# A change to a kernel

A Trainium2 kernel in raw Bass. Each change is traced through the code before it is run; then its result is given, and at the end why.

## The inputs

From the reference program:

~~~python
D_MODEL = 1024
BATCH = 1
SEQ = 1024
DEPTH = 1
DEC_BATCH = 8
DEC_SEQ = 4
PAST_LEN = 8192
PAGE_SIZE = 128
DN_HEADS = 4
DN_DK = 128
DN_DV = 128
DN_CONV = 4
DN_CHUNK = 64
GLA_HEADS = 4
GLA_DK = 64
GLA_DV = 128
GLA_GATE_RANK = 16
GLA_TAU = 16.0
GLA_CHUNK = 64
CONF_DIM = 512
CONF_WIDTH = 31
N_EXPERTS = 64
TOP_K = 8
N_GROUPS = 8
TOPK_GROUPS = 4
EXPERT_FF = 256
SHARED_FF = 256
ROUTE_SCALE = 2.5
MOE_BLOCK = 128
N_BRANCH = 3
BRANCH_DIM = 512
EPS = 1e-6
DN_QK = DN_HEADS * DN_DK
DN_V = DN_HEADS * DN_DV
DN_CONV_CH = 2 * DN_QK + DN_V
GLA_QK = GLA_HEADS * GLA_DK
GLA_V = GLA_HEADS * GLA_DV
IN_SIZES = (DN_CONV_CH, DN_V, DN_HEADS, DN_HEADS, GLA_QK, GLA_QK, GLA_V, GLA_V, GLA_GATE_RANK, 2 * CONF_DIM, N_BRANCH * D_MODEL)
IN_TOTAL = DN_CONV_CH + DN_V + 2 * DN_HEADS + 2 * GLA_QK + 2 * GLA_V + GLA_GATE_RANK + 2 * CONF_DIM + N_BRANCH * D_MODEL
kernel_name = "hybrid_deltanet_gla_conformer_moe_step"
F32 = jnp.float32
~~~

The reference program's inputs, by name, type and shape:

~~~text
x_prompt: float32 [1, 1024, 1024]
x_sample: float32 [8, 4, 1024]
state_delta: float32 [1, 8, 4, 128, 128]
state_delta_conv: float32 [1, 8, 3, 1536]
state_gla: float32 [1, 8, 4, 64, 128]
state_conv: float32 [1, 8, 30, 512]
c_prompt: float32 [1, 1024]
c_sample: float32 [8, 1024]
ada_w: float32 [1, 1024, 6144]
ada_b: float32 [1, 6144]
norm_mix_w: float32 [1, 1024]
w_in: float32 [1, 1024, 7704]
dn_conv_w: float32 [1, 4, 1536]
dn_A_log: float32 [1, 4]
dn_dt_bias: float32 [1, 4]
dn_norm_w: float32 [1, 128]
gla_gate_w: float32 [1, 16, 256]
gla_gate_b: float32 [1, 256]
gla_norm_w: float32 [1, 128]
conf_dw_w: float32 [1, 31, 512]
conf_dw_b: float32 [1, 512]
conf_ln_w: float32 [1, 512]
conf_ln_b: float32 [1, 512]
w_branch: float32 [1, 3, 512, 1024]
w_out: float32 [1, 1024, 1024]
norm_ffn_w: float32 [1, 1024]
router_w: float32 [1, 1024, 64]
router_bias: float32 [1, 64]
exp_w_gate: float32 [1, 64, 1024, 256]
exp_w_up: float32 [1, 64, 1024, 256]
exp_w_down: float32 [1, 64, 256, 1024]
sh_w_gate: float32 [1, 1024, 256]
sh_w_up: float32 [1, 1024, 256]
sh_w_down: float32 [1, 256, 1024]
final_norm_w: float32 [1024]
~~~

## The kernel

This version passes the check below. Parts that the changes do not touch are left out, as marked.

~~~python
from contextlib import ExitStack
import concourse.bass as bass
from concourse import mybir
F32 = mybir.dt.float32
ACT = mybir.ActivationFunctionType
ALU = mybir.AluOpType
AX = mybir.AxisListType
P = 128
D = 1024
KT = D // P
SEQ = 1024
SB, SL = 8, 4
NS = SB * SL
T = SEQ + NS
# ... lines 15 to 24 left out
E_N, FF = 64, 256
# ... lines 26 to 35 left out
WORK = 17920
class Area:
    def __init__(self, ap):
        self.ap, self.at, self.size = ap, 0, ap.shape[1]
    def take(self, *shape):
        n = 1
        for s in shape:
            n *= s
        piece = self.ap[:, self.at:self.at + n]
        self.at += n
        assert self.at <= self.size, (self.at, self.size)
        if len(shape) == 1:
            return piece
        names = "abcd"[:len(shape)]
        return piece.rearrange(f"p ({' '.join(names)}) -> p {' '.join(names)}", **dict(zip(names, shape)))
class Steps:
    def __init__(self, eng, sem):
        self.eng, self.sem, self.n, self.base = eng, sem, 0, 0
    def loop(self, i, per):
        self.base, self.first, self.per = self.n + i * per, self.n, per
        self.n = 0
    def end(self, count):
        assert self.n == self.per, (self.n, self.per)
        self.n, self.base = self.first + self.per * count, 0
    def done(self, ins):
        ins.then_inc(self.sem, 1)
        self.n += 1
    def wait(self):
        self.eng.wait_ge(self.sem, self.base + self.n)
    def __call__(self, ins):
        self.done(ins)
        self.wait()
def chunks(ap):
    return ap.rearrange("p (c w) -> p c w", c=NCH)
def wait_before_addressed(eng, sem, value, passed):
    eng.wait_ge(sem, value)
    eng.sem_inc(passed, 1)
def bcast(ap, *shape):
    return ap.to_broadcast([ap.shape[0], *shape])
def samples(ap):
    return ap[:, SEQ:T].rearrange("p (s l) -> p s l", l=SL)
class Core:
    def __init__(self, nc, ctx, a):
        self.nc, self.ctx, self.a = nc, ctx, a
# ... lines 80 to 89 stand in the diff
        self.causal = sb("causal", C)
        self.causal_s = sb("causal_s", NS)
        self.inseq = sb("inseq", SB)
        self.carry = sb("carry", T)
        self.pick = sb("pick", 3 * H, P)
        self.pick8 = sb("pick8", 8, P)
        self.unit8 = sb("unit8", 8, 8)
        self.prm = sb("prm", P)
        self.mod = sb("mod", 6 * KT, NSEQ)
        self.ps = ctx.enter_context(nc.psum_tensor("ps", [P, 8, 512], F32))
    def sem(self, name):
        self.sems.append(self.nc.alloc_semaphore(name))
        return self.sems[-1]
    def fresh_semaphores(self):
        self.nc.all_engine_barrier()
        self.nc.clear_and_free_semaphores(self.sems)
        self.nc.all_engine_barrier()
        self.sems = []
    def column(self, name, n=0):
        return self.prm[:, PRM[name] + n:PRM[name] + n + 1]
def setup(k):
    nc, a, ps = k.nc, k.a, k.ps
    w = Area(k.work[:, :])
    xin = w.take(9, D)
    prm_in = w.take(P)
    cin = w.take(D)
    csl = w.take(D)
    cT = w.take(KT, NSEQ)
    AW = 512
    NR = 3
    NB = 6 * D // AW
    ring = k.oT[:, :, :].rearrange("p a b -> p (a b)")[:, 0:NR * KT * AW].rearrange("p (s k n) -> p s k n", s=NR, k=KT)
    mod_rows = w.take(6 * D)
    x_loaded, prm_loaded, c_loaded = k.sem("x_loaded"), k.sem("prm_loaded"), k.sem("c_loaded")
    ada_loaded = [k.sem(f"ada_loaded{s}") for s in range(NR)]
# ... lines 125 to 132 left out
    with nc.Block() as block:
        @block.sync
        def _(sp):
# ... lines 136 to 143 left out
            for s in range(NR):
                sp.dma_start(ring[:, s], ada[:, :, s * AW:(s + 1) * AW]).then_inc(ada_loaded[s], 16)
            sp.dma_start(xin[:, 0:8, :], a["x_prompt"][0].rearrange("(t p) d -> p t d", p=P)).then_inc(x_loaded, 16)
            sp.dma_start(xin[0:NS, 8, :], a["x_sample"].rearrange("s l d -> (s l) d")).then_inc(x_loaded, 16)
            with sp.Fori(0, NB // NR - 1) as i:
                for s in range(NR):
                    sp.wait_ge(mod_done, i * NR + (s + 1))
                    sp.dma_start(ring[:, s], ada[:, :, bass.ds((i + 1) * (NR * AW) + s * AW, AW)])\
                      .then_inc(ada_loaded[s], 16)
        @block.gpsimd
        def _(g):
            st = Steps(g, pool_step)
# ... lines 156 to 214 left out
        def _(pe):
# ... lines 216 to 224 left out
            def mod_block(b, slot, times):
# ... lines 226 to 228 left out
                for j in range(KT):
                    ins = pe.matmul(ps[0:NSEQ, 4 + b % 2, :], cT[:, j, :], ring[:, slot, j, :], start=(j == 0), stop=(j == KT - 1))
# ... lines 231 to 244 left out
            for t in range(9):
                n = P if t < 8 else NS
                for half in range(2):
                    if t:
                        pe.wait_ge(x_copied if half else x_copied_v, t)
                    for j in range(4):
                        ins = pe.transpose(ps[:, 2 + half, j * P:j * P + n],
                                           xin[0:n, t, (4 * half + j) * P:(4 * half + j + 1) * P],
# ... lines 253 to 255 left out
        def _(v):
            st = Steps(v, dstep)
# ... lines 258 to 274 left out
def norm(k, tag, slot, first_loads):
    nc, ps = k.nc, k.ps
    w = Area(k.work[:, :])
# ... lines 278 to 281 left out
    with nc.Block() as block:
# ... lines 283 to 286 left out
        def _(act):
# ... lines 288 to 293 left out
            for j in range(KT):
                act.wait_ge(normed, j + 1)
                act.activation(k.hT[:, j, 0:SEQ], k.hT[:, j, 0:SEQ], ACT.Identity, scale=k.mod[:, (slot + 1) * KT + j, 0:1],
# ... lines 297 to 306 left out
        def _(v):
            st = Steps(v, dstep)
            v.wait_ge(summed, KT)
            v.tensor_scalar(chunks(rstd), ps[:, 0:NCH, 0:CW], 1.0 / D, EPS, ALU.mult, ALU.add).then_inc(scaled, 1)
            v.wait_ge(rooted, 1)
            st(v.reciprocal(rstd[:, :], rstd[:, :]))
            for j in range(KT):
                v.tensor_tensor(k.hT[:, j, :], k.xT[:, j, :], rstd[:, :], ALU.mult).then_inc(normed, 1)
            v.wait_ge(normed, KT)
            scale = k.mod[:, (slot + 1) * KT:(slot + 2) * KT, 1:NSEQ]
            s = k.hT[:, :, SEQ:T].rearrange("p k (s l) -> p k s l", l=SL)
            st(v.tensor_tensor(s, s, bcast(scale.unsqueeze(3), KT, SB, SL), ALU.mult))
            v.tensor_tensor(s, s, bcast(k.mod[:, slot * KT:(slot + 1) * KT, 1:NSEQ].unsqueeze(3), KT, SB, SL), ALU.add)
def delta_project(k):
    nc, a, ps = k.nc, k.a, k.ps
    w = Area(k.work[:, :])
# ... lines 323 to 326 left out
    spare = Area(k.oT[:, 4:12, :].rearrange("p a b -> p (a b)"))
    ring = spare.take(2, KT, 256)
# ... lines 329 to 332 left out
    before = spare.take(DNC, SB, DNK)
    prev_in = w.take(D + 512)
# ... lines 335 to 347 left out
    def first_loads(sp):
        for s in range(2):
            sp.dma_start(ring[:, s], win[:, :, s * 256:(s + 1) * 256]).then_inc(w_loaded[s], 16)
# ... lines 351 to 353 left out
    with nc.Block() as block:
        @block.sync
        def _(sp):
            with sp.Fori(0, (NBQ + NBZ) // 2 - 1) as i:
                for s in range(2):
                    sp.wait_ge(filled[1], i * 2 + (s + 1))
                    sp.dma_start(ring[:, s], win[:, :, bass.ds(i * 512 + (2 + s) * 256, 256)]).then_inc(w_loaded[s], 16)
# ... lines 361 to 366 left out
        def _(pe):
# ... lines 368 to 372 left out
            def block_of(i, s, b):
                pe.wait_ge(w_loaded[s], (i + 1) * 16)
                for u in range(2):
                    pe.wait_ge(emptied[u], b + 1)
                    for c in range(NCH):
                        for j in range(KT):
                            ins = pe.matmul(ps[:, 3 * u + c, 0:CW], ring[:, s, j, u * P:(u + 1) * P],
                                            k.hT[:, j, c * CW:(c + 1) * CW], start=(j == 0), stop=(j == KT - 1))
# ... lines 381 to 394 left out
        def _(act):
            st = Steps(act, astep)
            act.sem_inc(silu_done, 2)
# ... lines 398 to 400 left out
            with act.Fori(0, NBQ) as i:
                for u in range(2):
# ... lines 403 to 405 left out
                    act.activation(cs[:, u, :, 0:DNK], before[:, bass.ds(i * 2 + u, 1), :, :].rearrange("p a s r -> p (a s) r"), ACT.Copy)
                    act.activation(cs[:, u, :, DNK:], ps[:, 3 * u + 2, CW - NS:CW].rearrange("p (s l) -> p s l", l=SL),
                                   ACT.Copy).then_inc(emptied[u], 1)
                for u in range(2):
                    wait_before_addressed(act, conv_done[u], i + 2, act_passed)
                    act.activation(k.qkv[:, bass.ds(i * 2 + u, 1), :].rearrange("p a t -> p (a t)"), acc[:, u, :], ACT.Silu)\
# ... lines 412 to 421 left out
        def _(v):
            st = Steps(v, dstep)
# ... lines 424 to 426 left out
            for u in range(2):
                v.sem_inc(conv_done[u], 1)
            with v.Fori(0, NBQ) as i:
                st.loop(i, 2 * DNK)
                for u in range(2):
                    v.wait_ge(emptied[u], i + 2)
                    v.wait_ge(silu_done, i * 2 + (u + 1))
                    for tap in range(DNK + 1):
                        f = taps[:, bass.ds(i * 2 + (tap * DNC + u), 1)]
                        x, y = cin[:, u, tap:tap + SEQ], acc[:, u, 0:SEQ]
                        xs, ys = cs[:, u, :, tap:tap + SL], samples(acc[:, u, :])
                        if tap == 0:
                            v.tensor_copy(tails[:, bass.ds(i * 2 + u, 1), 0:DNK].rearrange("p a r -> p (a r)"), cin[:, u, SEQ:SEQ + DNK])
                            v.tensor_copy(tails[:, bass.ds(i * 2 + u, 1), DNK:].rearrange("p a (s r) -> p (a s) r", r=DNK), cs[:, u, :, SL:])
# ... lines 441 to 453 left out
OUTS = [("y_prompt", (1, SEQ, D)), ("y_sample", (SB, SL, D)),
# ... lines 455 to 458 left out
def delta_rows(k):
    nc, a, ps = k.nc, k.a, k.ps
    w = Area(k.work[:, k.work_after_qkv:])
    k.rows, k.rows8 = w.take(T), w.take(T)
    k.delta_area = w
    t = Area(k.oT[:, 4:12, :].rearrange("p a b -> p (a b)"))
# ... lines 465 to 473 left out
    with nc.Block() as block:
# ... lines 475 to 486 left out
        def _(pe):
# ... lines 488 to 494 left out
            for c in range(NCH):
                for j in range(KT):
                    ins = pe.matmul(ps[0:80, c, 0:CW], wsm[:, j, :], k.hT[:, j, c * CW:(c + 1) * CW],
# ... lines 498 to 500 left out
        def _(act):
            st = Steps(act, astep)
# ... lines 503 to 520 left out
        def _(v):
            st = Steps(v, dstep)
# ... lines 523 to 540 left out
def delta_rule(k):
    nc, a, ps = k.nc, k.a, k.ps
    w = k.delta_area
    t = Area(k.oT[:, 4:12, :].rearrange("p a b -> p (a b)"))
# ... lines 545 to 553 left out
    dec, AT, MT, P1, vb, kbe, kd, nwT, vn, qe, S = ([take(C) for _ in range(H)] for _ in range(11))
# ... lines 555 to 574 left out
    def columns(i):
        return bass.ds(i * C, C) if not isinstance(i, int) or i < NC else slice(SEQ, T)
    with nc.Block() as block:
# ... lines 578 to 630 left out
        def _(pe):
# ... lines 632 to 663 left out
            for half in range(2):
                for h in range(H):
                    pe.wait_ge(vexp_ready, h + 1)
                    pe.wait_ge(v_drained, at.v(e + 1 + half, h) + H)
                    pe.matmul(bankv(h)[:, :], kd[h][0:NS, :], k.qkv[0:NS, H + h, half * 512:(half + 1) * 512],
# ... lines 669 to 700 left out
        def _(act):
            act.sem_inc(s_drained, H)
# ... lines 703 to 766 left out
        def _(v):
            st = Steps(v, dstep)
# ... lines 769 to 793 left out
            for half in range(2):
                for h in range(H):
                    v.wait_ge(v_filled, at.v(e + 2 + half, h))
                    for b in range(4):
                        bb = 4 * half + b
# ... lines 799 to 816 left out
def gated_norm(k, tag, src, dst, weight, area, first_loads=None):
    nc, ps = k.nc, k.ps
# ... lines 819 to 822 left out
    with nc.Block() as block:
# ... lines 824 to 852 left out
        def _(v):
            st = Steps(v, dstep)
# ... lines 855 to 865 left out
def gla_project(k):
    nc, a, ps = k.nc, k.a, k.ps
    w = Area(k.work[:, :])
# ... lines 869 to 873 left out
    ring = Area(k.work[:, 8 * T:k.work_after_qkv]).take(2, KT, 256)
# ... lines 875 to 880 left out
    with nc.Block() as block:
        @block.sync
        def _(sp):
            sp.dma_start(gw[64:80, :], a["gla_gate_w"][0]).then_inc(gw_loaded, 16)
            for b in range(NB):
# ... lines 886 to 888 left out
                sp.dma_start(ring[:, b % 2], win[:, :, c0:c0 + 256]).then_inc(w_loaded[b % 2], 16)
        @block.tensor
        def _(pe):
            for b in range(NB):
                pe.wait_ge(w_loaded[b % 2], 16 * (b // 2 + 1))
                for u in range(2):
# ... lines 895 to 897 left out
                    for c in range(NCH):
                        for j in range(KT):
                            ins = pe.matmul(ps[:, 3 * u + c, 0:CW], ring[:, b % 2, j, u * P:(u + 1) * P],
                                            k.hT[:, j, c * CW:(c + 1) * CW], start=(j == 0), stop=(j == KT - 1))
# ... lines 902 to 911 left out
        def _(act):
            st = Steps(act, astep)
# ... lines 914 to 930 left out
        def _(v):
            st = Steps(v, dstep)
# ... lines 933 to 941 left out
def gla_rule(k):
    nc, a, ps = k.nc, k.a, k.ps
    w = Area(k.work[:, 8 * T:])
    t = Area(k.oT[:, 10:12, :].rearrange("p a b -> p (a b)"))
    pick_w, carry_w = Area(k.pick[:, :, :].rearrange("p a b -> p (a b)")), Area(k.carry[:, :])
# ... lines 947 to 953 left out
    S = [carry_w.take(2, P) for _ in range(2)]
# ... lines 955 to 967 left out
    def columns(i):
        return bass.ds(i * C, C) if not isinstance(i, int) or i < NC else slice(SEQ, T)
    def level_bank(h, n):
        return ps[0:n, 2 * (h % 2):2 * (h % 2) + 2, :].rearrange("p a b -> p (a b)")
    with nc.Block() as block:
# ... lines 973 to 993 left out
        def _(pe):
# ... lines 995 to 1022 left out
            for n in range(2 * H):
                h, half = divmod(n, 2)
# ... lines 1025 to 1027 left out
                pe.matmul(ps[0:GDK, 6, :], kdv[p][0:NS, 0, GDK * hh:GDK * hh + GDK],
                          vexp[h][0:NS, half * 512:(half + 1) * 512], start=True, stop=True).then_inc(S_filled, 1)
# ... lines 1030 to 1044 left out
        def _(act):
            act.sem_inc(T_drained, 2)
            act.sem_inc(O_drained, 1)
# ... lines 1048 to 1115 left out
        def _(v):
            v.sem_inc(L_drained, 2)
# ... lines 1118 to 1158 left out
            for n in range(2 * H):
                h, half = divmod(n, 2)
                v.wait_ge(S_filled, NC + n + 1)
                for b in range(4):
                    bb = 4 * half + b
# ... lines 1164 to 1180 left out
def conformer_and_merge(k):
    nc, a, ps = k.nc, k.a, k.ps
    w = Area(k.work[:, :])
# ... lines 1184 to 1186 left out
    cin, cs, before = w.take(CFK + T), w.take(SB, CFK + SL), w.take(CFC, SB * CFK)
    taps, tails, last = w.take(CFK + 1, CFC), w.take(CFC, CFK + NS), w.take(CFC * P)
    norm_w = Area(k.work[:, once:w.at])
# ... lines 1190 to 1192 left out
    first = Area(k.work[:, once:])
    prev_in, taps_in = first.take(2, CFC * P), first.take(P)
    assert first.at <= CFK + T + SB * (CFK + SL)
# ... lines 1196 to 1210 left out
    k.out_ring = Area(k.oT[:, 0:4, :].rearrange("p a b -> p (a b)")).take(2, KT, 256)
    k.out_loaded = [k.sem(f"po_w_loaded{s}") for s in range(2)]
    def load_merge(sp, q, m, n):
        s = q % 2
        sp.dma_start(ring_g[:, s], win[:, :, bass.ds(m * P + (COL["br"] + n * D), P)]).then_inc(w_loaded[s], 16)
        sp.dma_start(ring_v[:, s, 0:4], wb[n][:, :, bass.ds(m * P, P)]).then_inc(w_loaded[s], 16)
    def load_item(sp, q):
# ... lines 1218 to 1221 left out
        for ring, c0 in ((ring_g, CFC * P), (ring_v, 0)):
            c0 += COL["conf"] + x * P
            sp.dma_start(ring[:, q % 2], win[:, :, c0:c0 + P]).then_inc(w_loaded[q % 2], 16)
# ... lines 1225 to 1231 left out
    gated_norm(k, "gn", k.gla[:, 4:8, :], k.oT[:, 4:8, :], k.column("gla_norm_w"), Area(k.work[:, 0:4 * T]), first_loads)
    with nc.Block() as block:
# ... lines 1234 to 1255 left out
        def _(pe):
            def gate(s, wait_drained):
                if wait_drained is not None:
                    pe.wait_ge(sig_done, wait_drained)
                for c in range(NCH):
                    for j in range(KT):
                        ins = pe.matmul(ps[:, c, 0:CW], ring_g[:, s, j, :], k.hT[:, j, c * CW:(c + 1) * CW],
# ... lines 1263 to 1279 left out
            for q, (kind, x, n) in enumerate(ITEMS):
                pe.wait_ge(w_loaded[q % 2], 32 * (q // 2 + 1))
                gate(q % 2, q or None)
                value(q % 2, q or None, k.hT[:, :, :] if kind == "glu" else k.oT[:, 4 * n:4 * n + 4, :], KT if kind == "glu" else 4)
# ... lines 1284 to 1343 left out
        def _(v):
            st = Steps(v, dstep)
            def merge_item(s, q, out, start):
                v.wait_ge(v_filled, q + 1)
                v.wait_ge(sig_done, q + 1)
                if start:
                    v.tensor_tensor(chunks(out), ps[:, 3:6, 0:CW], chunks(sig[:, s, :]), ALU.mult).then_inc(v_drained, 1)
                    v.wait_ge(v_drained, q + 1)
                    v.sem_inc(item_done, 1)
# ... lines 1353 to 1362 left out
            for q, (kind, x, n) in enumerate(ITEMS):
                if kind == "merge":
                    merge_item(q % 2, q, k.merged[:, x, :], n == 0)
                else:
# ... lines 1367 to 1371 left out
                    v.sem_inc(item_done, 1)
# ... lines 1373 to 1406 left out
            with v.Fori(0, KT // 2 - 1) as i:
                for s in range(2):
                    merge_item(s, i * 2 + (NI + 2 + s), k.merged[:, bass.ds(i * 2 + (2 + s), 1), :].rearrange("p a t -> p (a t)"), False)
# ... lines 1410 to 1422 left out
def project_out(k):
    nc, ps = k.nc, k.ps
    w = Area(k.work[:, KT * T:])
    ring, w_loaded = k.out_ring, k.out_loaded
    k.gate_tmp = w.take(KT, SB, SL)
    filled, drained = k.sem("po_filled"), k.sem("po_drained")
    with nc.Block() as block:
        @block.sync
        def _(sp):
            for b in range(2, 4):
                sp.wait_ge(filled, 2 * (b - 1))
                load_out(k, sp, b)
        @block.tensor
        def _(pe):
            for m in range(KT):
                b, u = divmod(m, 2)
                pe.wait_ge(w_loaded[b % 2], 16 * (b // 2 + 1))
                if m >= 2:
                    pe.wait_ge(drained, m - 1)
                for c in range(NCH):
                    for j in range(KT):
                        ins = pe.matmul(ps[:, 3 * u + c, 0:CW], ring[:, b % 2, j, u * P:(u + 1) * P],
                                        k.merged[:, j, c * CW:(c + 1) * CW], start=(j == 0), stop=(j == KT - 1))
                ins.then_inc(filled, 1)
        @block.vector
        def _(v):
            for m in range(KT):
                v.wait_ge(filled, m + 1)
                add_gated(v, k, m, 2, ps[:, 3 * (m % 2):3 * (m % 2) + 3, :]).then_inc(drained, 1)
            v.wait_ge(drained, KT)
            for m in range(KT):
                s = samples(k.xT[:, m, :])
                v.tensor_tensor(s, s, k.gate_tmp[:, m], ALU.add)
NT = 9
NG, TOPG, EG, TOPK = 8, 4, 8, 8
# ... lines 1458 to 1471 stand in the diff
    k.expert_tab = w.take(NBLK).bitcast(mybir.dt.int32)
    k.offset_tab = w.take(NBLK).bitcast(mybir.dt.int32)
    k.end_tab = w.take(E_N).bitcast(mybir.dt.int32)
    k.moe_rest = w.at
    k.u_rows = k.nc.dram_tensor("u_rows", (ROWS, D), F32, kind="Internal").ap()
    k.y_rows = k.nc.dram_tensor("y_rows", (ROWS, D), F32, kind="Internal").ap()
def route(k):
    nc, a, ps = k.nc, k.a, k.ps
    w = Area(k.ring[:, 0:2 * SLOT])
    gates = w.take(NT, E_N)
    rw, bias, brow = w.take(KT, E_N), w.take(E_N), w.take(E_N)
    s, sb, msk, sel = w.take(NT, E_N), w.take(NT, E_N), w.take(NT, E_N), w.take(NT, E_N)
    top2, grp = w.take(NT * NG, 8), w.take(NT, NG)
    gt, eq, before = w.take(NT, NG, NG), w.take(NT, NG, NG), w.take(NG, NG)
    rank, pen, top8, total = w.take(NT, NG), w.take(NT, NG), w.take(NT, 8), w.take(NT)
    prefix, cnt = w.take(NT + 1, E_N), w.take(E_N)
    nblk, bend, steps_row = w.take(E_N), w.take(E_N), w.take(E_N)
    place, slots, slot_gate = w.take(NT, E_N), w.take(NT, TOPK), w.take(NT, TOPK)
    slot_i, blk_i, lane_i = (w.take(NT, TOPK).bitcast(mybir.dt.int32) for _ in range(3))
    blk, lane = w.take(NT, TOPK), w.take(NT, TOPK)
    iota_i, iota_f = w.take(NBLK).bitcast(mybir.dt.int32), w.take(NBLK)
    tok_i, tok, empty = w.take(NT + 1).bitcast(mybir.dt.int32), w.take(NT + 1), w.take(NBLK)
    column, passed_end = w.take(2), w.take(NBLK)
# ... lines 1495 to 1501 stand in the diff
    logits_T = big[0:E_N, 0:T]
    at_lane, at_blk = [], []
    for place_w in (Area(big), Area(tw.take(PW))):
        at_lane.append(place_w.take(TOPK, P))
        at_blk.append(place_w.take(TOPK, 2, NBLK))
    sw = Area(k.ring[:, 2 * SLOT:3 * SLOT])
    wg, wu, wd = sw.take(KT, FF), sw.take(KT, FF), sw.take(2, D)
    zero = at_blk[1].rearrange("p s g n -> p (s g n)")[:, 0:D]
    names = ("logits_copied", "router_loaded", "shared_loaded", "logits", "scored", "bias_ready", "zeroed", "zeros_stored",
             "u_turned", "u_drained", "u_stored0", "u_stored1", "sh_filled", "sh_drained", "sh_hid_ready", "sel_ready", "counted",
             "column_ready", "column_turned", "steps_ready", "stepped", "lanes_ready", "placed", "route_step",
             "route_pool_step", "iota_ready", "token_ready", "quartered", "spread_ready")
    q = {n: k.sem("rt_" + n) for n in names}
    SH = [(n, f) for f in range(2) for n in "gu"] + [("d", m) for m in range(KT)]
    def first_loads(sp):
        sp.dma_start(rw[:, :, :], a["router_w"][0].rearrange("(k p) e -> p k e", p=P)).then_inc(q["router_loaded"], 16)
        sp.dma_start(brow[0:1, :], a["router_bias"]).then_inc(q["router_loaded"], 16)
    norm(k, "ffn", 3, first_loads)
    with nc.Block() as block:
        @block.sync
        def _(sp):
            sp.dma_start(wg[:, :, :], a["sh_w_gate"][0].rearrange("(k p) f -> p k f", p=P)).then_inc(q["shared_loaded"], 16)
            sp.dma_start(wu[:, :, :], a["sh_w_up"][0].rearrange("(k p) f -> p k f", p=P)).then_inc(q["shared_loaded"], 16)
            sp.dma_start(wd[:, :, :], a["sh_w_down"][0].rearrange("(k p) d -> p k d", p=P)).then_inc(q["shared_loaded"], 16)
            sp.wait_ge(q["zeroed"], 1)
            for t in range(8):
                sp.dma_start(k.y_rows[t * P:(t + 1) * P, :], zero[:, :]).then_inc(q["zeros_stored"], 16)
            sp.dma_start(k.y_rows[SEQ:T, :], zero[0:NS, :]).then_inc(q["zeros_stored"], 16)
            for rows_of in (k.y_rows, k.u_rows):
                sp.dma_start(rows_of[T:ROWS, :], zero[:, :]).then_inc(q["zeros_stored"], 16)
            for t in range(NT):
                n = tokens_of(t)
                sp.wait_ge(q["u_drained"], 2 * t + 2)
                sp.dma_start(k.u_rows[t * P:t * P + n, :], rows[0:n, t % 2, :]).then_inc(q[f"u_stored{t % 2}"], 16)
            sp.wait_ge(q["zeros_stored"], 16 * 11)
            sp.wait_ge(q["u_stored0"], 80)
            sp.wait_ge(q["u_stored1"], 64)
        @block.gpsimd
        def _(g):
            st = Steps(g, q["route_pool_step"])
            g.memset(zero[:, :], 0.0).then_inc(q["zeroed"], 1)
            g.iota(iota_i[:, :], pattern=[[1, NBLK]], base=0, channel_multiplier=0)
            g.iota(tok_i[:, 0:NT], pattern=[[P, NT]], base=1, channel_multiplier=1)
            g.iota(tok_i[:, NT:NT + 1], pattern=[[0, 1]], base=T + 1, channel_multiplier=1)
# ... lines 1546 to 1548 left out
            st(g.memset(steps_row[0:1, :], float(SLOT)))
            g.sem_inc(q["spread_ready"], 1)
            g.tensor_copy(iota_f[:, :], iota_i[:, :])
            g.tensor_copy(tok[:, :], tok_i[:, :])
            g.memset(steps_row[0:1, NW - 1:E_N:NW], float(-(NW - 1) * SLOT)).then_inc(q["iota_ready"], 1)
# ... lines 1554 to 1557 left out
        def _(pe):
            pe.wait_ge(q["router_loaded"], 32)
            for c in range(NCH):
                for j in range(KT):
                    ins = pe.matmul(ps[0:E_N, c, 0:CW], rw[:, j, :], k.hT[:, j, c * CW:(c + 1) * CW], start=(j == 0), stop=(j == KT - 1))
# ... lines 1563 to 1570 left out
            for t in range(NT):
                n = tokens_of(t)
                for half in range(2):
                    if t >= 2:
                        pe.wait_ge(q["u_drained"], 2 * (t - 2) + half + 1)
                    for j in range(4):
                        ins = pe.transpose(ps[0:n, 2 * (t % 2) + half, j * P:(j + 1) * P],
                                           k.hT[:, 4 * half + j, t * P:t * P + n], k.ident[:, :])
                    ins.then_inc(q["u_turned"], 1)
            pe.wait_ge(q["shared_loaded"], 48)
            for i, (kind, x) in enumerate(SH):
# ... lines 1582 to 1588 left out
                for c in range(NCH):
                    cc = slice(c * CW, (c + 1) * CW)
                    if kind in "gu":
                        ww = wg if kind == "g" else wu
                        for j in range(KT):
                            ins = pe.matmul(out[:, c, :], ww[:, j, x * P:(x + 1) * P], k.hT[:, j, cc],
# ... lines 1595 to 1633 left out
        def _(act):
# ... lines 1635 to 1641 left out
            for t in range(NT):
                n = tokens_of(t)
                for half in range(2):
                    act.wait_ge(q["u_turned"], 2 * t + half + 1)
                    if t >= 2:
                        act.wait_ge(q[f"u_stored{t % 2}"], 16 * (t // 2))
                    r = rows[0:n, t % 2, :].rearrange("p (g j c) -> p g c j", g=4, j=KT)[:, 2 * half:2 * half + 2]
                    act.activation(r, ps[0:n, 2 * (t % 2) + half, :].rearrange("p (g c j) -> p g c j", g=2, j=KT),
                                   ACT.Copy).then_inc(q["u_drained"], 1)
            for i, (kind, x) in enumerate(SH):
# ... lines 1652 to 1654 left out
                dst = {"g": sg, "u": su}[kind] if kind in "gu" else k.hT[:, x, :]
# ... lines 1656 to 1658 left out
        def _(v):
            st = Steps(v, q["route_step"])
# ... lines 1661 to 1665 left out
            st(v.tensor_tensor(sb[:, :, :], s[:, :, :], bcast(bias.unsqueeze(1), NT, E_N), ALU.add))
            for t in range(NT):
                for g in range(NG):
                    ins = v.max(top2[:, t * NG + g, :], sb[:, t, g * EG:(g + 1) * EG])
# ... lines 1670 to 1679 left out
            st(v.tensor_tensor(msk.rearrange("p t (g e) -> p t g e", g=NG), sb.rearrange("p t (g e) -> p t g e", g=NG),
# ... lines 1681 to 1693 left out
            v.sem_inc(q["sel_ready"], 1)
# ... lines 1695 to 1712 left out
            v.sem_inc(q["column_ready"], 1)
# ... lines 1714 to 1720 left out
            st(v.tensor_copy(lane[:, :, :], lane_i[:, :, :]))
            for t in range(0, NT, 3):
                st(v.tensor_tensor(match[:, :, :, :], bcast(slots[:, t:t + 3, :].unsqueeze(3), 3, TOPK, E_N),
                                   bcast(place[:, t:t + 3, :].unsqueeze(2), 3, TOPK, E_N), ALU.is_equal))
                st(v.tensor_tensor(match[:, :, :, :], match[:, :, :, :], bcast(gates[:, t:t + 3, :].unsqueeze(2), 3, TOPK, E_N), ALU.mult))
                st(v.tensor_reduce(slot_gate[:, t:t + 3, :], match[:, :, :, :], AX.X, ALU.add))
            v.wait_ge(q["column_turned"], 1)
            st(v.tensor_copy(column[0:E_N, :], ps[0:E_N, 7, 0:2]))
            st(v.tensor_copy(k.end_tab[0:1, :], bend[0:1, :]))
            v.tensor_scalar(passed_end[0:E_N, :], iota_f[0:E_N, :], column[0:E_N, 0:1], None, ALU.is_ge).then_inc(q["steps_ready"], 1)
            v.wait_ge(q["zeros_stored"], 16 * 11)
            for t in range(NT):
                if t >= 2:
                    v.wait_ge(q["placed"], t - 1)
                lanes, blks = at_lane[t % 2], at_blk[t % 2]
                v.tensor_tensor(lanes[:, :, :], bcast(lane[:, t, :].unsqueeze(2), TOPK, P), bcast(iota_f[:, 0:P].unsqueeze(1), TOPK, P), ALU.is_equal)
                st(v.tensor_tensor(blks[:, :, 0, :], bcast(blk[:, t, :].unsqueeze(2), TOPK, NBLK), bcast(iota_f.unsqueeze(1), TOPK, NBLK), ALU.is_equal))
                v.tensor_tensor(blks[:, :, 1, :], blks[:, :, 0, :], bcast(slot_gate[:, t, :].unsqueeze(2), TOPK, NBLK), ALU.mult)
                st(v.tensor_scalar(blks[:, :, 0, :], blks[:, :, 0, :], tok[:, t:t + 1], None, ALU.mult))
                v.sem_inc(q["lanes_ready"], 1)
            v.wait_ge(q["stepped"], 1)
            v.tensor_copy(k.expert_tab[0:1, :], ps[0:1, 7, 0:NBLK])
            v.tensor_copy(k.offset_tab[0:1, :], ps[0:1, 7, NBLK:2 * NBLK])
            v.wait_ge(q["placed"], NT)
            st(v.tensor_scalar(empty[:, :], ps[:, 6, 0:NBLK], 0.0, tok[:, NT:NT + 1], ALU.is_equal, ALU.mult))
            v.scalar_tensor_tensor(k.token_idx[:, :], ps[:, 6, 0:NBLK], -1.0, empty[:, :], ALU.add, ALU.add)
            v.scalar_tensor_tensor(token_f[:, :], ps[:, 6, 0:NBLK], -1.0, empty[:, :], ALU.add, ALU.add)
            st(v.tensor_copy(k.token_gate[:, :], ps[:, 6, NBLK:2 * NBLK]))
            v.sem_inc(q["token_ready"], 1)
            v.wait_ge(q["spread_ready"], 1)
            st(v.tensor_scalar(quarter_i[:, :], quarter_i[:, :], 5, None, ALU.arith_shift_right))
            st(v.tensor_copy(quarter[:, :], quarter_i[:, :]))
            v.wait_ge(q["quartered"], 1)
            for x in range(4):
                v.tensor_scalar(k.quarter_idx[:, :, x], ps[:, 6 + x // 2, (x % 2) * NBLK:(x % 2 + 1) * NBLK], 4.0, quarter[:, 0:1],
# ... lines 1756 to 1762 stand in the diff
    idx_in, idx_out = w.take(4, 2).bitcast(mybir.dt.int32), w.take(2).bitcast(mybir.dt.int32)
    u_quarters = k.u_rows.rearrange("t (g c) -> (t g) c", g=4)
    DOWN = 2 * KT * FF
# ... lines 1766 to 1772 stand in the diff
    idx_in_ready, idx_out_ready, passed, sp_passed = (k.sem("ex_" + x) for x in ("idx_in_ready", "idx_out_ready", "passed", "sp_passed"))
    def over_ranges(eng, run):
        total = eng.value_load(k.end_tab[0:1, E_N - 1:E_N], min_val=1, max_val=NBLK)
        run(*RANGES[0])
        for first, last in RANGES[1:]:
            with eng.If(total > first):
                run(first, last)
    with nc.Block() as block:
        @block.sync
        def _(sp):
            def load(e, s):
                w_s = k.ring[:, s * SLOT:(s + 1) * SLOT]
                for g, name in enumerate(("exp_w_gate", "exp_w_up")):
                    sp.dma_start(w_s[:, g * KT * FF:(g + 1) * KT * FF],
                                 a[name][0, bass.ds(e, 1)].rearrange("e (p k) f -> p (e k f)", k=KT))\
                      .then_inc(weights_loaded[s], 16)
                sp.dma_start(w_s[:, DOWN:SLOT],
# ... lines 1790 to 1795 stand in the diff
                sp.sem_inc(weights_ready, 1)
            with sp.Fori(0, (E_N - NW) // NW) as i:
                for s in range(NW):
                    sp.wait_ge(weights_loaded[(s - 1) % NW], (i + (1 if s == 0 else 2)) * 48)
                    sp.sem_inc(weights_ready, 1)
                    before = sp.value_load(k.end_tab[0:1, bass.ds(i * NW + s, 1)], min_val=1, max_val=NBLK)
                    wait_before_addressed(sp, down_done, before, sp_passed)
                    load(i * NW + (NW + s), s)
            for e in range(NW + (E_N - NW) // NW * NW, E_N):
                sp.wait_ge(weights_loaded[(e - 1) % NW], ((e - 1) // NW + 1) * 48)
                sp.sem_inc(weights_ready, 1)
                before = sp.value_load(k.end_tab[0:1, e - NW:e - NW + 1], min_val=1, max_val=NBLK)
                wait_before_addressed(sp, down_done, before, sp_passed)
                load(e, e % NW)
            sp.wait_ge(weights_loaded[(E_N - 1) % NW], ((E_N - 1) // NW + 1) * 48)
            sp.sem_inc(weights_ready, 1)
        @block.gpsimd
        def _(g):
            def gather(n, u):
                if not (isinstance(n, int) and n < 2):
                    g.wait_ge(x_turned, n - 1)
                    g.sem_inc(passed, 1)
                g.tensor_copy(idx_in[:, :, u:u + 1], k.quarter_idx[:, bass.ds(n, 1), :].rearrange("p a x -> p x a"))\
                 .then_inc(idx_in_ready, 1)
                g.wait_ge(idx_in_ready, n + 1)
                g.sem_inc(passed, 1)
                for x in range(4):
                    g.indirect_dma_start(out=x_rows[:, u, x * 256:(x + 1) * 256], out_offset=None, in_=u_quarters,
                                         in_offset=bass.IndirectOffsetOnAxis(idx_in[:, x, u:u + 1], 0)).then_inc(gathered[u], 16)
            def add(n, u):
                if not (isinstance(n, int) and n == 0):
                    g.wait_ge(added, n * 16)
                    g.sem_inc(passed, 1)
                g.tensor_copy(idx_out[:, u:u + 1], k.token_idx[:, bass.ds(n, 1)]).then_inc(idx_out_ready, 1)
                g.wait_ge(idx_out_ready, n + 1)
                g.sem_inc(passed, 1)
                g.wait_ge(y_by_act, n + 2)
                g.sem_inc(passed, 1)
                g.wait_ge(y_by_dve, n + 2)
                g.sem_inc(passed, 1)
                g.indirect_dma_start(out=k.y_rows, out_offset=bass.IndirectOffsetOnAxis(idx_out[:, u:u + 1], 0),
                                     in_=y_out[:, u, :], in_offset=None, compute_op=ALU.add).then_inc(added, 16)
            def run(first, last):
                for n in range(3):
                    gather(first + n, n % 2)
                for n in range(2):
                    gather(first + n + 3, (n + 1) % 2)
                    add(first + n, n)
                with g.Fori(1, (last - first) // 2 - 2) as j:
                    for r in range(2):
                        gather(j * 2 + (first + 3 + r), (1 + r) % 2)
                        add(j * 2 + (first + r), r)
                gather(last - 1, 1)
                for n in range(last - 4, last):
                    add(n, n % 2)
                g.wait_ge(added, 16 * last)
            over_ranges(g, run)
        def offset_of(pe, n):
            return pe.value_load(k.offset_tab[0:1, bass.ds(n, 1)], min_val=0, max_val=(NW - 1) * SLOT)
        @block.tensor
        def _(pe):
            def up(n, u):
                e = pe.value_load(k.expert_tab[0:1, bass.ds(n, 1)], min_val=0, max_val=E_N - 1)
# ... lines 1859 to 1865 stand in the diff
                ins.then_inc(up_done, 1)
            def down(n, u):
                off = offset_of(pe, n)
                pe.wait_ge(hid_copied, n + 1)
                pe.wait_ge(y_by_act, n + 1)
# ... lines 1871 to 1877 stand in the diff
                pe.wait_ge(hid_done, n + 1)
                if not (isinstance(n, int) and n == 0):
                    pe.wait_ge(hid_copied, n)
                for j in range(2):
                    ins = pe.transpose(ps[:, 4, j * P:(j + 1) * P], hid[:, u, j * P:(j + 1) * P], k.ident[:, :])
                ins.then_inc(hid_turned, 1)
            def run(first, last):
                up(first, 0)
                turn_hid(first, 0)
                with pe.Fori(0, (last - first) // 2 - 1) as j:
                    for r in range(2):
                        n, u = j * 2 + (first + 1 + r), (1 + r) % 2
                        up(n, u)
                        down(j * 2 + (first + r), 1 - u)
                        turn_hid(n, u)
                up(last - 1, 1)
                down(last - 2, 0)
                turn_hid(last - 1, 1)
                down(last - 1, 1)
            over_ranges(pe, run)
        @block.scalar
        def _(act):
            def silu(n, u):
                act.wait_ge(up_done, n + 1)
                act.activation(sg[:, u, :], ps[:, 2 + u, 0:FF], ACT.Silu).then_inc(silu_done, 1)
            def copy_y(n, u):
                act.wait_ge(down_done, n + 1)
                if not (isinstance(n, int) and n < 2):
                    act.wait_ge(added, (n - 1) * 16)
                act.activation(y_out[:, u, 0:512], ps[:, 5, :], ACT.Copy).then_inc(y_by_act, 1)
            def copy_hid(n, u):
                act.wait_ge(hid_turned, n + 1)
                act.activation(hidT[:, u, :, :].rearrange("p a b -> p (a b)"), ps[:, 4, 0:FF], ACT.Copy).then_inc(hid_copied, 1)
            act.sem_inc(y_by_act, 1)
            def run(first, last):
                silu(first, 0)
                copy_hid(first, 0)
                def step(n, u):
                    silu(n, u)
                    copy_y(n - 1, 1 - u)
                    copy_hid(n, u)
                step(first + 1, 1)
                step(first + 2, 0)
                with act.Fori(1, (last - first) // 2 - 1) as j:
                    for r in range(2):
                        step(j * 2 + (first + 1 + r), (1 + r) % 2)
                silu(last - 1, 1)
                copy_y(last - 2, 0)
                copy_hid(last - 1, 1)
                copy_y(last - 1, 1)
            over_ranges(act, run)
        @block.vector
        def _(v):
            def turn_x(n, u, half):
                v.wait_ge(gathered[u], (half + 1) * 64)
                if not (isinstance(n, int) and n < 2):
                    v.wait_ge(up_done, n - 1)
                v.transpose(xT[:, u, :, :].rearrange("p j (x c) -> p x j c", x=4),
                            x_rows[:, u, :].rearrange("p (x j c) -> p x j c", x=4, j=KT)).then_inc(x_turned, 1)
            def hidden(n, u):
                v.wait_ge(silu_done, n + 1)
                v.scalar_tensor_tensor(hid[:, u, :].rearrange("p (k f) -> p f k", k=2),
                                       sg[:, u, :].rearrange("p (f k) -> p f k", k=2), k.token_gate[:, bass.ds(n, 1)],
                                       ps[:, 2 + u, FF:2 * FF].rearrange("p (f k) -> p f k", k=2),
                                       ALU.mult, ALU.mult).then_inc(hid_done, 1)
            def copy_y(n, u):
                v.wait_ge(down_done, n + 1)
# ... lines 1945 to 1955 stand in the diff
                    hidden(n, u)
                    copy_y(n - 1, 1 - u)
                step(first + 1, 1, first // 2 + 1)
                step(first + 2, 0, first // 2 + 1)
                with v.Fori(1, (last - first) // 2 - 1) as j:
                    for r in range(2):
                        step(j * 2 + (first + 1 + r), (1 + r) % 2, j + (first // 2 + 1))
                hidden(last - 1, 1)
                copy_y(last - 2, 0)
                copy_y(last - 1, 1)
            over_ranges(v, run)
def add_shared(v, k, st):
    for m in range(KT):
        gate = k.mod[:, 5 * KT + m, :]
        x = k.xT[:, m, :]
        v.scalar_tensor_tensor(x[:, 0:SEQ], k.hT[:, m, 0:SEQ], gate[:, 0:1], x[:, 0:SEQ], ALU.mult, ALU.add)
    ys, xs = (z[:, :, SEQ:T].rearrange("p k (s l) -> p k s l", l=SL) for z in (k.hT, k.xT))
    st(v.tensor_tensor(ys, ys, bcast(k.mod[:, 5 * KT:6 * KT, 1:NSEQ].unsqueeze(3), KT, SB, SL), ALU.mult))
    st(v.tensor_tensor(xs, xs, ys, ALU.add))
def finish(k):
    nc, a, ps = k.nc, k.a, k.ps
    w = Area(k.big[:, :])
    rows, out, squares = w.take(NT, D), w.take(3, D), w.take(2, D)
    rows_of = w.take(3, D)
    spread = [w.take(KT, P), w.take(KT, NS), w.take(KT, P)]
    total, eps = w.take(NT), w.take(1)
    loaded, stored = [k.sem(f"fi_loaded{t}") for t in range(NT)], [k.sem(f"fi_stored{u}") for u in range(3)]
    spread_ready, spread_turned, rows_ready, turned, summed, scaled, rooted, finished, eps_ready, dstep = (
        k.sem("fi_" + x) for x in ("spread_ready", "spread_turned", "rows_ready", "turned", "summed", "scaled", "rooted",
                                   "finished", "eps_ready", "dve_step"))
    def banks(t):
        return 6 if t % 2 == 0 else 0
    with nc.Block() as block:
        @block.sync
        def _(sp):
# ... lines 1991 to 2028 left out
        def _(act):
# ... lines 2030 to 2035 left out
            for t in range(NT):
# ... lines 2037 to 2040 left out
                act.activation(total[0:n, t:t + 1], total[0:n, t:t + 1], ACT.Sqrt, scale=1.0 / D, bias=eps[0:n, :]).then_inc(rooted, 1)
        @block.vector
        def _(v):
            st = Steps(v, dstep)
# ... lines 2045 to 2065 left out
def step_program(nc, a):
    with ExitStack() as ctx:
# ... lines 2068 to 2072 left out
        gated_norm(k, "dn", k.qkv[:, 2 * H:3 * H, :], k.oT[:, 0:H, :], k.column("dn_norm_w"), Area(k.work[:, 0:2 * H * T]))
# ... lines 2074 to 2104 left out
~~~

## The check

Each version is built for the chip and then run in the instruction-level simulator with its race detector on. The run must end, and the outputs must be finite and agree with the reference within bounds. A version can fail by a data race, a semaphore race, a deadlock, NaN or inf, wrong values, a read of memory that it has not written, or a refusal by the build. The simulator fills memory that was never written with NaN and refuses most reads of bytes that still belong to an earlier tile. The race detector takes semaphore waits and drains, with what follows from them, as order. Queue order serves between TensorE's matmuls and transposes, except in the row-tile case below; on another engine it does not order a compute instruction's write after an earlier compute instruction's read, whatever the distance. It also counts as data races, when nothing orders them, two engines on one PSUM bank and 32-partition quadrant, reads included; two matmuls from different row tiles of one tiling mode into one bank and quadrant; and two Pool instructions in which different Q7 cores both read or both write the same 16 partitions, the cores being counted from each operand's start partition. A wait on an engine's compute instruction covers its earlier compute instructions. Most reads of SBUF or PSUM bytes last written under another tensor's name are refused, padding included.

## Change 1, to the kernel above

~~~diff
--- before.py
+++ after.py
@@ -80,10 +80,10 @@
         self.sems = []
         sb = lambda name, *shape: ctx.enter_context(nc.sbuf_tensor(name, [P, *shape], F32))
         self.xT = sb("xT", KT, T)
-        self.hT = sb("hT", KT, T)
-        self.big = sb("big", 12 * T + WORK)
+        self.big = sb("big", 12 * T + WORK + KT * T)
         self.oT = self.big[:, 0:12 * T].rearrange("p (a b) -> p a b", b=T)
-        self.work = self.big[:, 12 * T:]
+        self.work = self.big[:, 12 * T:12 * T + WORK]
+        self.hT = self.big[:, 12 * T + WORK:].rearrange("p (a b) -> p a b", b=T)
         self.ident = sb("ident", P)
         self.ones = sb("ones", P)
         self.pair = sb("pair", LEVELS + 1, C)
@@ -1458,14 +1458,15 @@
 NBLK = (E_N + (T * TOPK) // P + 1) // 2 * 2
 assert NBLK * P >= T * TOPK and NBLK >= E_N + (T * TOPK - 1) // P
 SLOT = 3 * KT * FF
-NW = 3
+NW = 4
+MOE = 12 * T + WORK - (NW - 1) * SLOT
 RANGES = ((0, 3 * E_N // 2), (3 * E_N // 2, 7 * E_N // 4), (7 * E_N // 4, NBLK))
 ROWS = T + P
 def tokens_of(t):
     return P if t < 8 else NS
 def plan_moe(k):
-    k.ring = k.big[:, 0:NW * SLOT]
-    w = Area(k.big[:, NW * SLOT:])
+    k.ring = k.big[:, MOE:MOE + NW * SLOT]
+    w = Area(k.big[:, 0:MOE])
     k.token_idx = w.take(NBLK).bitcast(mybir.dt.int32)
     k.quarter_idx = w.take(NBLK, 4).bitcast(mybir.dt.int32)
     k.token_gate = w.take(NBLK)
@@ -1495,7 +1496,7 @@
     token_f, spread, quarter_i, quarter = w.take(NBLK), w.take(4, P), w.take(1).bitcast(mybir.dt.int32), w.take(1)
     PW = TOPK * (P + 2 * NBLK)
     big = w.take(PW)
-    tw = Area(k.big[:, NW * SLOT + k.moe_rest:])
+    tw = Area(k.big[:, k.moe_rest:MOE])
     sg, su, hid = tw.take(T), tw.take(T), tw.take(2, T)
     rows = tw.take(2, D)
     match = big[:, 0:NT // 3 * TOPK * E_N].rearrange("p (t s e) -> p t s e", t=NT // 3, s=TOPK)
@@ -1756,7 +1757,7 @@
                                 ALU.mult, ALU.add)
 def experts(k):
     nc, a, ps = k.nc, k.a, k.ps
-    w = Area(k.big[:, NW * SLOT + k.moe_rest:])
+    w = Area(k.big[:, k.moe_rest:MOE])
     x_rows, xT = w.take(2, D), w.take(2, KT, P)
     sg, hid, hidT = w.take(2, FF), w.take(2, FF), w.take(2, 2, P)
     y_out = w.take(2, D)
@@ -1766,7 +1767,7 @@
     weights_loaded = [k.sem(f"ex_weights_loaded{s}") for s in range(NW)]
     weights_ready = k.sem("ex_weights_ready")
     gathered = [k.sem(f"ex_gathered{u}") for u in range(2)]
-    added = k.sem("ex_added")
+    added, shared_added = k.sem("ex_added"), k.sem("ex_shared_added")
     x_turned, up_done, silu_done, hid_done, hid_turned, hid_copied, down_done, y_by_act, y_by_dve = (
         k.sem("ex_" + x) for x in ("x_turned", "up_done", "silu_done", "hid_done", "hid_turned",
                                    "hid_copied", "down_done", "y_by_act", "y_by_dve"))
@@ -1790,6 +1791,8 @@
                              a["exp_w_down"][0, bass.ds(e, 1)].rearrange("e (p k) d -> p (e k d)", k=2))\
                   .then_inc(weights_loaded[s], 16)
             for e in range(NW):
+                if e == NW - 1:
+                    sp.wait_ge(shared_added, 1)
                 load(e, e)
             for e in range(NW - 1):
                 sp.wait_ge(weights_loaded[e], 48)
@@ -1859,7 +1862,7 @@
                 off = offset_of(pe, n)
                 pe.wait_ge(x_turned, n + 1)
                 pe.wait_ge(weights_ready, e + 1)
-                gate_up = k.big[:, bass.ds(off, DOWN)].rearrange("p (g k f) -> p k g f", g=2, f=FF)
+                gate_up = k.ring[:, bass.ds(off, DOWN)].rearrange("p (g k f) -> p k g f", g=2, f=FF)
                 for j in range(KT):
                     ins = pe.matmul(ps[:, 2 + u, :].rearrange("p (g f) -> p g f", f=FF), xT[:, u, j, :], gate_up[:, j],
                                     start=(j == 0), stop=(j == KT - 1))
@@ -1871,7 +1874,7 @@
                 pe.wait_ge(y_by_dve, n + 1)
                 for half in range(2):
                     for j in range(2):
-                        ins = pe.matmul(ps[:, 5 + half, :], hidT[:, u, j, :], k.big[:, bass.ds(off + (DOWN + j * D + half * 512), 512)],
+                        ins = pe.matmul(ps[:, 5 + half, :], hidT[:, u, j, :], k.ring[:, bass.ds(off + (DOWN + j * D + half * 512), 512)],
                                         start=(j == 0), stop=(j == 1))
                 ins.then_inc(down_done, 1)
             def turn_hid(n, u):
@@ -1945,11 +1948,14 @@
                 if not (isinstance(n, int) and n < 2):
                     v.wait_ge(added, (n - 1) * 16)
                 v.tensor_copy(y_out[:, u, 512:D], ps[:, 6, :]).then_inc(y_by_dve, 1)
-            add_shared(v, k, Steps(v, k.sem("ex_shared_step")))
+            shared_step = Steps(v, k.sem("ex_shared_step"))
             v.sem_inc(y_by_dve, 1)
             def run(first, last):
                 turn_x(first, 0, first // 2)
                 turn_x(first + 1, 1, first // 2)
+                if first == 0:
+                    add_shared(v, k, shared_step)
+                    v.sem_inc(shared_added, 1)
                 hidden(first, 0)
                 def step(n, u, half):
                     turn_x(n + 1, 1 - u, half)
~~~

### Trace

1. Hunks in order.
- `Core`: `hT` becomes the last `KT * T` columns of `big`. `work` is cut to `WORK` columns.
- `NW` goes from 3 to 4, and `MOE` is new. `k.ring` moves to `big[:, MOE:MOE + NW * SLOT]`, and the MoE tables move to `big[:, 0:MOE]`.
- `route`: `tw` becomes `big[:, k.moe_rest:MOE]`.
- `experts`: `w` becomes the same range.
- Semaphore `shared_added` is new.
- `sync`: `load(3, 3)` waits for `shared_added`.
- `up` and `down` index `k.ring` in place of `k.big`.
- `vector`: `add_shared` moves into `run`, after two `turn_x`, with an increment of `shared_added`.

2. Column map. T = 1024 + 32 = 1056, so `12 * T` = 12672 and `12 * T + WORK` = 30592. `KT * T` = 8448, so `big` has 39040 columns. oT is 0..12672, work is 12672..30592 and hT is 30592..39040. SLOT = 3*8*256 = 6144, so MOE = 30592 - 18432 = 12160. The ring slots are 12160..18304, 18304..24448, 24448..30592 and 30592..36736. Slot 3 is the first 6144 columns of hT, and slots 0 to 2 hold everything from 12160 to the end of work. The separate `hT` tensor is gone, so the SBUF total is unchanged.

3. Does the table area still fit? Before, `w` was `big[:, 18432:30592]`, which is 12160 columns; now it is `big[:, 0:12160]`, also 12160. `moe_rest` is the same number, so `tw` and the `experts` area keep their sizes. This closes by equality.

4. Do the weight loop counts hold for NW = 4? The prologue loads experts 0..3 and raises `weights_ready` three times after waits on slots 0, 1 and 2 at 48. The Fori runs (64 - 4)//4 = 15 trips.
- i = 0, s = 0 waits for `weights_loaded[3]` at 48, raises ready to 4, reads `end_tab[0]` and loads expert 4 into slot 0.
- i = 0, s = 1 waits for slot 0 at 96 (expert 4).
- i = 7, s = 2 waits for slot 1 at 9*48 (expert 33) and loads expert 34.
- i = 14, s = 3 waits for slot 2 at 16*48 (expert 62) and loads 63.
The tail range(64, 64) is empty. The last wait is slot 3 at 16*48, and ready ends at 64. Each slot's wait is for its full latest count, with no later load of that slot yet issued. The counts are right.

5. Do offsets follow? `steps_row` gets SLOT, and every fourth entry gets -3*SLOT, written by `steps_row[0:1, NW - 1:E_N:NW]`. `offset_of` has max (NW-1)*SLOT = 18432, and 18432 + 6144 = 24576 is the ring's width. `k.ring` indexing adds MOE to both reads. Consistent.

6. Can `sp.wait_ge(shared_added, 1)` hang? Until it passes, `weights_ready` stays 0 and PE stands in `up(0)`. DVE needs `turn_x(0)` and `turn_x(1)`, which wait for `gathered[0]` and `gathered[1]` at 64. The Pool's `gather(0)` and `gather(1)` have no `x_turned` wait. Neither `turn_x` with n < 2 waits for `up_done`. DVE then reaches `add_shared`, which needs no other engine. There is no cycle. `run(*RANGES[0])` is outside the `If`, and first == 0 is met exactly once.

7. Is hT free when slot 3 is loaded? The readers of hT in `add_shared` come before the `st(...)` on `ys` and on `xs`. A wait on an engine's compute instruction covers its earlier compute instructions, and `v.sem_inc(shared_added, 1)` follows the second `st` wait. PE reads slot 3 only after `weights_ready` 4. The DMA write after those reads is ordered.

8. `route` takes its scratch from `k.ring[:, 0:2 * SLOT]`, whose place changed from big 0..12288 to big 12160..24448. By the takes, `gates` is 9*64 = 576 columns at 12160..12736, `rw` is 512 at 12736..13248, `bias` is 13248..13312 and `brow` is 13312..13376. In work columns (minus 12672), `rw` is work 64..576 and `brow` is work 640..704. Before, `rw` was big 576..1088, inside oT.

9. When is `rw` written? `first_loads` issues `sp.dma_start(rw[:, :, :], ...)` and `brow`, and it is handed to `norm(k, "ffn", 3, first_loads)`. Those loads therefore run with the norm. The norm takes its scratch with `w = Area(k.work[:, :])`, whose pieces begin at work column 0, that is big 12672. Its `rstd` is T wide: `chunks(rstd)` is written from the three PSUM banks and `rstd[:, :]` multiplies a row of 1056. Does the scratch cover work 64..704? `take` hands out consecutive columns from 0 and `rstd` alone is 1056 wide. If it is first, it is work 0..1056 and contains all of `rw` and `brow`. If another piece stands first, that piece starts at column 0 and the run of pieces reaches at least 1056, so columns 64..704 belong to scratch either way. The lines naming the takes (278 to 281) are left out, but the start at 0 and the width of `rstd` are printed.

10. Is the load ordered against the scratch? `first_loads` itself has no wait, only two `dma_start` with `router_loaded`. The only consumer wait on it is `pe.wait_ge(q["router_loaded"], 32)` in route's later block. The printed norm instructions on scalar and vector wait for `summed`, `rooted` and `normed`, none raised by this load. Between `with nc.Block()` and `def _(act)` stand only lines 283 to 286, which is room for the sync header, the call and the scalar decorator. The Trainium skill's overview says engines run in parallel and synchronise only through semaphores, so the DMA and the norm's writes and reads are unordered on these bytes.

11. Could a norm write precede the load safely in practice? The DMA is issued at the block's start. The scratch is written by compute while the transfer is in flight or after it. Either order also damages something: `rw` gets scratch values over it, or, if `rstd` is the first piece, `rstd` gets router weights. The race report needs only the missing order.

12. Other moves: the shared weights in slot 2 (24448..30592) are loaded in route's own block, after the norm's block, as are the `zero` memset and iota writes. `finish` takes about 19.7K columns of a larger `big`. Neither adds an early write.

13. Weighing: the expert pipeline, semaphore counts and the reuse of hT close. The router-weight load during the norm lands in the norm's own scratch with nothing between them, on every schedule. Finite wrong values could follow, but the race detector is expected to report two unordered SBUF accesses first.

Verdict before the run: it fails with a data race (chance of passing: 5 in 100).

### Result

The version failed with a data race.

~~~text
RaceCondition: Single-core race (core 0)
WRITE(big) without proper synchronization with prior op WRITE(big) that updates rt_router_loaded to 16, but this WRITE only waited on rt_router_loaded >= 0 since its last clear or decrement (608 increments before that are not counted). The prior op is SDMA packets on HWDGE queue of SP (qSPDynamicHW) engines 0,1,2,3,4,5,6,7,8,9,10,11,12,13,14,15 (#147 on engine 0).
Prior Instruction I-6792 :  SP DMACopy out=[dt.float32@big_set+12736:[[39040, 128], [64, 8], [1, 64]]] in=[dt.float32@in_router_w_set:[[64, 128], [8192, 8], [1, 64]]] queue=qSPDynamicHW mode=Copy oob_is_err=True cce_op=AluOpType.bypass single_packet=False ant_dge_precooked=True  update:S[rt_router_loaded]+=16
Current Instruction I-6796 : ACT Activation out=[dt.float32@big_set+12672:[[39040, 128], [1, 1056]]] in=[dt.float32@xT_set:[[8448, 128], [1, 1056]], 0, 1, 0] func=ActivationFunctionType.Square  update:S[ffn_squared]++1
~~~

## Trying a fix

Steps 8 to 10 found this fault: I-6792 loads `rw` at `big` 12736, and I-6796 writes the norm's Square result over 12672..13728 without waiting for `rt_router_loaded`. The repair moves `rw` and `brow` out of `work`, into the spare end of `tw`.

~~~diff
--- before.py
+++ after.py
@@ -1481,5 +1481,5 @@
     w = Area(k.ring[:, 0:2 * SLOT])
     gates = w.take(NT, E_N)
-    rw, bias, brow = w.take(KT, E_N), w.take(E_N), w.take(E_N)
+    bias = w.take(E_N)
     s, sb, msk, sel = w.take(NT, E_N), w.take(NT, E_N), w.take(NT, E_N), w.take(NT, E_N)
     top2, grp = w.take(NT * NG, 8), w.take(NT, NG)
@@ -1506,4 +1506,5 @@
         at_lane.append(place_w.take(TOPK, P))
         at_blk.append(place_w.take(TOPK, 2, NBLK))
+    rw, brow = tw.take(KT, E_N), tw.take(E_N)
     sw = Area(k.ring[:, 2 * SLOT:3 * SLOT])
     wg, wu, wd = sw.take(KT, FF), sw.take(KT, FF), sw.take(2, D)
~~~

`moe_rest` is 1104, and the takes from `tw` reach 1104 + 4224 + 2048 + 3104 = 10480. `rw` and `brow` then fill 10480..11056, below MOE = 12160 and below the norm's scratch at 12672. No printed take shares them. The remaining risk is an unprinted use of that part of `oT`, or a second fault in the four-slot ring behind this one; the counts in step 4 hold, so a pass is likely. Chance of passing: 87 in 100.

The patched version passed the check.

The pass confirms that `rw` and `brow` no longer meet the norm's scratch; the patched version was not run on a chip. This cures the fault by address, with no wait added, and keeps the whole change; it gives up 576 of the 1680 spare columns of `tw`. "No printed take shares them" holds within `route` and `experts`, but not over the whole kernel: the ring of `setup` covers 0..12288 in an earlier phase, and `out` in `finish` covers 9216..12288 in a later one.

## Why change 1 failed

The check's rule decides: two unordered writes to the same bytes are a race. In the passing kernel `rw` lay at big 576..1088, inside oT and outside `work`; disjoint addresses protected it, not a wait.

A chip could be harmed (not run): the Trainium skill's overview says engines run in parallel and synchronise only through semaphores, so squares can replace the router weights.

The trace in hindsight. Steps 8 to 10 decided it. Step 9 rested on the left-out takes; the message settles that the Square's output is 1056 columns from column 0 of the scratch. Step 11's "`rstd` gets router weights" held only if `rstd` is the first piece, and it is not: the message puts the Square's output over `rw` and `brow`, so it is that output, not `rstd`, that could get router weights. Step 10's claim that PE's is the only wait on `router_loaded` covers printed lines only. Step 7 places the readers of `hT` before the two `st(...)` calls, but both of those instructions read `hT` too; the increment of `shared_added` follows the wait of the second, so its conclusion stands. The recounts hold: 60 + 3 + 1 = 64 in step 4, 12160 columns in step 3, 19722 in step 12. The patched version's pass supports the closures of steps 4 to 7 in the simulator; it settles nothing about a chip.

To carry over. When a change moves the base of a shared buffer, recompute the absolute columns of each early load carved from it. Every access to those columns on the load's partitions while the load may be in flight must be ordered against it, or else the columns must be disjoint.
